# A change to a kernel

A Trainium2 kernel in raw Bass for eight cores. Each change is traced through the code before it is run; then its result is given, and at the end why.

## The inputs

From the reference program:

~~~python
D_MODEL = 1024
BATCH = 8
SEQ = 2048
DEPTH = 1
N_HEADS = 8
HEAD_DIM = 128
ATTN_WIDTH = N_HEADS * HEAD_DIM
CONV_WIDTH = D_MODEL
CONV_K = 3
MOBA_BLOCK = 256
MOBA_TOPK = 3
QUERY_CHUNK = 64
D_FF = 2816
LN_EPS = 1e-5
ALPHA = (2.0 * DEPTH) ** 0.25
BETA = (8.0 * DEPTH) ** -0.25
SPLITS = (ATTN_WIDTH, 2 * ATTN_WIDTH, 3 * ATTN_WIDTH,
          3 * ATTN_WIDTH + CONV_WIDTH, 3 * ATTN_WIDTH + 2 * CONV_WIDTH,
          3 * ATTN_WIDTH + 3 * CONV_WIDTH)
PROJ_COLS = 3 * ATTN_WIDTH + 3 * CONV_WIDTH + 2 * D_MODEL
def setup_inputs(seed: int = 0) -> dict:
    key = jax.random.key(seed)
    ks = jax.random.split(key, 20)
    nrm = jax.random.normal
    L = DEPTH
    x = nrm(ks[0], (BATCH, SEQ, D_MODEL), jnp.float32)
    ffn1_w_up = nrm(ks[1], (L, D_MODEL, 2 * D_FF), jnp.float32) * D_MODEL ** -0.5
    ffn1_w_down = nrm(ks[2], (L, D_FF, D_MODEL), jnp.float32) * (D_FF ** -0.5 * BETA)
    ln1_g = 1.0 + 0.02 * nrm(ks[3], (L, D_MODEL), jnp.float32)
    ln1_b = 0.02 * nrm(ks[4], (L, D_MODEL), jnp.float32)
    col_scale = jnp.ones((PROJ_COLS,), jnp.float32).at[2 * ATTN_WIDTH:3 * ATTN_WIDTH].set(BETA)
    w_in = nrm(ks[5], (L, D_MODEL, PROJ_COLS), jnp.float32) * D_MODEL ** -0.5 * col_scale
    b_gate = 0.1 * nrm(ks[6], (L, 2 * D_MODEL), jnp.float32)
    conv_w = nrm(ks[7], (L, CONV_K, CONV_WIDTH), jnp.float32) * CONV_K ** -0.5
    conv_b = 0.02 * nrm(ks[8], (L, CONV_WIDTH), jnp.float32)
    w_proj_attn = nrm(ks[9], (L, ATTN_WIDTH, D_MODEL), jnp.float32) * ATTN_WIDTH ** -0.5
    w_proj_conv = nrm(ks[10], (L, CONV_WIDTH, D_MODEL), jnp.float32) * CONV_WIDTH ** -0.5
    w_out = nrm(ks[11], (L, D_MODEL, D_MODEL), jnp.float32) * (D_MODEL ** -0.5 * BETA)
    ln2_g = 1.0 + 0.02 * nrm(ks[12], (L, D_MODEL), jnp.float32)
    ln2_b = 0.02 * nrm(ks[13], (L, D_MODEL), jnp.float32)
    ffn2_w_up = nrm(ks[14], (L, D_MODEL, 2 * D_FF), jnp.float32) * D_MODEL ** -0.5
    ffn2_w_down = nrm(ks[15], (L, D_FF, D_MODEL), jnp.float32) * (D_FF ** -0.5 * BETA)
    ln3_g = 1.0 + 0.02 * nrm(ks[16], (L, D_MODEL), jnp.float32)
    ln3_b = 0.02 * nrm(ks[17], (L, D_MODEL), jnp.float32)
    return {"x": x, "ffn1_w_up": ffn1_w_up, "ffn1_w_down": ffn1_w_down,
            "ln1_g": ln1_g, "ln1_b": ln1_b, "w_in": w_in, "b_gate": b_gate,
            "conv_w": conv_w, "conv_b": conv_b, "w_proj_attn": w_proj_attn,
            "w_proj_conv": w_proj_conv, "w_out": w_out, "ln2_g": ln2_g, "ln2_b": ln2_b,
            "ffn2_w_up": ffn2_w_up, "ffn2_w_down": ffn2_w_down,
            "ln3_g": ln3_g, "ln3_b": ln3_b}
~~~

## The kernel

This version passes the check below. Parts that the changes do not touch are left out, as marked.

~~~python
from contextlib import ExitStack
import numpy as np
import concourse.bass as bass
import concourse.mybir as mybir
from concourse.bass_utils import run_bass_kernel_spmd
F32 = mybir.dt.float32
BF16 = mybir.dt.bfloat16
ALU = mybir.AluOpType
AF = mybir.ActivationFunctionType
AX = mybir.AxisListType
D = 1024
S = 2048
T = 512
NT = S // T
DFF = 2816
NJ = DFF // 128
NH = 8
ALPHA = 2.0 ** 0.25
LN_EPS = 1e-5
EPS_S = LN_EPS / (ALPHA * ALPHA)
C_FFN = 0.5 / ALPHA
C_MIX = 1.0 / ALPHA
SCALE = 128 ** -0.5
NSLOT = 7
NEG = -1.0e30
STAGES = ("U1", "D1", "K", "Q", "V", "C", "GP", "W", "U2", "D2")
STAGE_BLOCKS = {"U1": 352, "D1": 176, "K": 64, "Q": 64, "V": 64, "C": 192, "GP": 256, "W": 64, "U2": 352, "D2": 176}
# ... lines 28 to 32 left out
PANELS = _n
GP_ORDER = [("GA", 0, 0), ("GA", 0, 1)]
# ... lines 35 to 38 left out
GP_POS = {k: i for i, k in enumerate(GP_ORDER)}
def blocks_of(unit):
    kind = unit[0]
# ... lines 42 to 48 left out
    if kind in ("K", "Q", "W"):
# ... lines 50 to 55 left out
    if kind in ("GA", "PP"):
# ... lines 57 to 59 left out
def panel_key(unit, i):
    stage, blocks = blocks_of(unit)
    late = unit[0] == "D" and unit[1:3] == (2, 2) and unit[3] >= 8 - HELD
    return stage, unit[1], blocks[i] // 16, late
def pack_weights(inp):
    w_in = inp["w_in"][0]
    out = np.empty((PANELS, 128, 16, 128), np.float32)
    def put(stage, blk, sub):
        out[STAGE_PANEL0[stage] + blk // 16, :, blk % 16, :] = sub
    def group(stage, b0, W, col0, nk):
        for k in range(nk):
            put(stage, b0 + k, W[k * 128:(k + 1) * 128, col0:col0 + 128])
# ... lines 72 to 87 left out
    for c in range(8):
# ... lines 89 to 91 left out
        for u in range(2):
            group("GP", 8 * GP_POS["GA", c, u], w_in, 6144 + 1024 * u + c * 128, 8)
            W = inp["w_proj_attn" if u == 0 else "w_proj_conv"][0]
            group("GP", 8 * GP_POS["PP", c, u], W, c * 128, 8)
    return out.reshape(-1)
def pack_vec(inp):
    def col(v):
        return np.asarray(v, np.float32).reshape(-1, 128).T
    parts = [col(inp["ln1_g"][0]), col(inp["ln1_b"][0]), col(inp["ln2_g"][0]), col(inp["ln2_b"][0]),
             col(inp["ln3_g"][0]), col(inp["ln3_b"][0]), col(inp["b_gate"][0]),
             col(inp["conv_w"][0][0]), col(inp["conv_w"][0][1]), col(inp["conv_w"][0][2]),
             col(inp["conv_b"][0])]
    return np.ascontiguousarray(np.concatenate(parts, axis=1))
NV = 96
V_LN = [(0, 8), (16, 24), (32, 40)]
V_BG = 48
V_CW = (64, 72, 80)
V_CB = 88
NCST = 256 + 64
# ... lines 111 to 124 left out
def tanh_form(t, w, j):
    return (t, w) not in ((0, 1), (3, 2)) and ((t, w) != (1, 1) or j >= 8)
def bare(t, li):
    return t == 3 and li > 0
def rows_of(t):
    return [(h, s) for h in range(NH) for s in range(4)]
def row_chunks(t, s):
    return 4 * t + s + 1
def row_pieces(t, s):
    n = 128 * row_chunks(t, s)
    return [(k, min(512, n - k)) for k in range(0, n, 512)]
def row_exps(t, s):
    n = 128 * row_chunks(t, s)
    if t < 2:
        return [(0, n, 0, 0)]
    last = 512 * (len(row_pieces(t, s)) - 1)
    return [(k, min(256, n - k), k // 256, 0 if k < last else 1) for k in range(0, n, 256)]
def exp_of(t, s, p):
    return max(i for i, (k, n, _, _) in enumerate(row_exps(t, s)) if k < 512 * p + 512)
def score_parts(t, s):
    n = len(row_pieces(t, s))
    return (range(0, n), range(0)) if n <= 2 else (range(0, n - 1), range(n - 1, n))
def together(t):
    return (4, 4, 2, 1)[t]
def turned_at(t, h, s):
    if t == 0:
        return 2048 * (h % 2), 512, 128 * s
    if t == 3:
        return 2048 * (s % 2), 128, 0
    w = 128 * together(t)
    return 0, w, 128 * (s % together(t))
def turns_of(t, s):
    n = row_chunks(t, s)
    return [range(c, min(c + 8, n)) for c in range(0, n, 8)]
def stage_ffn(t, w):
    out = [("U", t, w, j, u) for j in range(NJ) for u in range(2)]
    return out + [("D", t, w, n, part) for n in range(8) for part in range(2)]
def with_norm(units, t, li, at, step, rows=True):
    pieces = {at: [("LM", t, li)], at + 1: [("LR", t, li)]}
    for c in range(8):
        pieces.setdefault(at + 2 + c * step, []).append(("LX", t, li, c))
        if rows:
            pieces[at + 2 + c * step].append(("LF", t, li, c))
    out = []
    for i, x in enumerate(units):
        out += pieces.pop(i, []) + [x]
    for i in sorted(pieces):
        out += pieces[i]
    return out
HELD = 4
def mixed(convs, ups):
    out = []
    convs, ups = list(convs), list(ups)
    step = max(1, len(ups) // max(1, len(convs)))
    while convs or ups:
        out += convs[:1] + ups[:step]
        convs, ups = convs[1:], ups[step:]
    return out
def fill_of(t):
    convs = [("C", t, c, p) for c in range(8) for p in range(3)]
    def ups(tt, w, j0=0):
        return [("U", tt, w, j, u) for j in range(j0, NJ) for u in range(2)]
    def downs(tt, w, n0=0, n1=8):
        return [("D", tt, w, n, part) for n in range(n0, n1) for part in range(2)]
    if t == 0:
        return mixed(convs[:8], ups(1, 1, 8)) + mixed(convs[8:], downs(1, 1))
    if t == 3:
        return mixed(convs, ups(2, 2)) + downs(2, 2, 0, 8 - HELD)
    out = mixed(convs[:12], ups(t - 1, 2)) + downs(t - 1, 2)
    return out + with_norm(mixed(convs[12:], ups(t + 1, 1)), t - 1, 2, 2, 4) + downs(t + 1, 1)
def stage_rows(t):
    rows = rows_of(t)
    fill = fill_of(t)
    weight = [11 if u[0] == "D" else 0 if u[0][0] == "L" else 8 for u in fill]
    total = sum(weight)
    done = 0
    out = []
    def turned(p, half):
        if half and len(turns_of(t, p[2])) == 1:
            return []
        return [("T",) + p + (half,), (("TD",) if half == 0 else ("TA",)) + p]
    def product(p):
        if t == 3:
            return [("PV",) + p, ("DV",) + p]
        g = together(t)
        return [("PV",) + p, ("AO", t, p[1], p[2] // g)] if p[2] % g == g - 1 else []
    def back(p):
        if t < 3:
            return []
        return [("OT",) + p] + ([("AO", t, p[1], p[2] // 2)] if p[2] % 2 == 1 else [])
    def scaled(p):
        return [("SC",) + p] if t < 3 else []
    p = pp = None
    for r, (h, s) in enumerate(rows):
        mine = []
        while fill and (done < total * (r + 1) / len(rows) or fill[0][0][0] == "L"):
            done += weight.pop(0)
            mine.append(fill.pop(0))
        row = (t, h, s)
        n = len(mine)
        cuts = (n + 2) // 3, (2 * n + 2) // 3
        if t in (0, 3) and any(u[0] == "D" for u in mine):
            cuts = 0, 1 if t == 0 else 2
        A, B, C = mine[:cuts[0]], mine[cuts[0]:cuts[1]], mine[cuts[1]:]
        out += [("S",) + row + (0,), ("S",) + row + (1,), ("RM",) + row + (0,), ("RM",) + row + (1,)]
        if t == 3:
            out += A + (turned(p, 0) if p else []) + (product(pp) if pp else []) + [("EX",) + row + (0,), ("EX",) + row + (1,)]
            out += [("E" if kept_back(u) else "EV",) + u for u in A] + B + (turned(p, 1) if p else []) + (back(pp) if pp else []) + C
            pp, p = p, row
            continue
        out += A + (product(pp) if pp else []) + [("EX",) + row + (0,), ("EX",) + row + (1,)]
        out += turned(p, 0) if p else []
        out += (scaled(row) if t == 0 else []) + B + (back(pp) if pp else [])
        out += turned(p, 1) if p else []
        out += (scaled(row) if t > 0 else []) + C
        pp, p = p, row
    last = [product(pp) + turned(p, 0), back(pp) + turned(p, 1), product(p), back(p)]
    return out + fill, last
def kept_back(u):
    return u[0] == "D" or (u[0] == "C" and u[3] == 1)
def plan():
    out = stage_ffn(0, 1)
    out += with_norm([("U", 1, 1, j, u) for j in range(8) for u in range(2)], 0, 0, 3, 1, False)
    for t in range(NT):
        kqv = [("K", t, h) for h in range(NH)] + [("Q", t, h) for h in range(NH)]
        kqv += [("V", t, i, sp) for i in range(4) for sp in range(2)]
        if t >= 2:
            kqv.append(("GS", t))
        if t > 0:
            kqv = with_norm(kqv, t - 1, 1, 3, 2)
        else:
            for c in range(8):
                kqv.insert(9 + 2 * c, ("LF", 0, 0, c))
        out += kqv
        rows, last = stage_rows(t)
        out += [("X", t)] + rows + [("X", None)]
        gp = [(k, t, c, u) for (k, c, u) in GP_ORDER]
        tail = []
        for x in last:
            tail += x + [gp.pop(0)]
        if t < 3:
            gp = with_norm(gp, t + 1, 0, 0, 2)
        out += tail + gp
        if t == 3:
            out += [("PL",)]
        out += [("W", t, n) for n in range(8)]
    held = [("D", 2, 2, n, part) for n in range(8 - HELD, 8) for part in range(2)]
    out += with_norm(held, 3, 1, 2, 0, False) + [("E",) + u for u in held]
    units = stage_ffn(3, 2)
    last = []
    for i, x in enumerate(units):
        last += [x] + ([("LF", 3, 1, (i - 3) // 2)] if 3 <= i < 19 and i % 2 else []) + ([("PL",)] if i == 2 * NJ - 1 else [])
    out += with_norm(last, 2, 2, 32, 2)
    out += [("LM", 3, 2), ("LR", 3, 2)] + [(k, 3, 2, c) for c in range(8) for k in ("LX", "LF")]
    return out
PLAN = plan()
TAKEN = {x[1:] for x in PLAN if x[0] == "E"}
TAKEN_V = {x[1:] for x in PLAN if x[0] in ("E", "EV")}
PANEL_FEED = []
PANEL_NO = {}
PANEL_END = {}
for _u in PLAN:
    _stage, _blocks = blocks_of(_u)
    for _i in range(len(_blocks)):
        _key = panel_key(_u, _i)
        if _key not in PANEL_NO:
            PANEL_NO[_key] = len(PANEL_FEED)
            PANEL_FEED.append(_key)
        PANEL_END[PANEL_NO[_key]] = (_u, _i)
class Signals:
    def __init__(self, nc, es, names, table):
        self.handle = {k: es.enter_context(nc.semaphore(k)) for k in names}
        self.count = dict.fromkeys(names, 0)
        self.known = table
        self.values = {}
    def sig(self, name, *key):
        self.count[name] += 1
        self.values[(name,) + key] = self.count[name]
        return self.handle[name], 1
    def landed(self, name, *key):
        self.count[name] += 16
        self.values[(name,) + key] = self.count[name]
        return self.handle[name], 16
    def at(self, name, *key):
        if self.known is None:
            return self.handle[name], 1
        return self.handle[name], self.known[(name,) + key]
SIGNALS = ["mm", "silu", "gh", "hid", "resid", "sq", "acc", "lnd", "xc", "msq", "rstd", "xhat", "xbn", "xfn", "kt", "ks", "km", "qv",
           "vva", "vvd", "gsel", "bmax", "negm", "bias", "expp", "psc", "ta", "td", "rec", "dv", "ao", "cvh", "halo_in", "ub",
           "halo_out", "tapa", "tap", "co", "sga", "gy", "mrg", "setup", "cons", "lntab", "xca", "xcd", "xfl", "vecl", "identl", "tril", "pastl"] + \
          ["xbl%d" % t for t in range(1, NT)] + ["xq%d" % c for c in range(8)] + ["slot%d" % i for i in range(NSLOT)] + \
          ["spw%d" % c for c in range(8)] + ["rl%d" % c for c in range(8)] + ["st%d" % c for c in range(8)]
def build_program(table):
    nc = bass.Bass("TRN2", target_bir_lowering=False)
    xT = nc.dram_tensor("xT", [D, S], F32, kind="ExternalInput").ap()
    wpk = nc.dram_tensor("wpk", [PANELS * 128 * 2048], F32, kind="ExternalInput").ap()
    vecd = nc.dram_tensor("vec", [128, NV], F32, kind="ExternalInput").ap()
    cstd = nc.dram_tensor("cst", [128, NCST], F32, kind="ExternalInput").ap()
    outT = nc.dram_tensor("outT", [D, S], F32, kind="ExternalOutput").ap()
    spill = [nc.dram_tensor("spill%d" % t, [8, 128, T], F32).ap() for t in range(NT)]
    xTv = xT.rearrange("(c p) s -> p c s", p=128)
    oTv = outT.rearrange("(c p) s -> p c s", p=128)
    with ExitStack() as es:
        def sb(name, shape, dt):
            return es.enter_context(nc.sbuf_tensor(name, shape, dt))
        G = Signals(nc, es, SIGNALS, table)
        sig, at, landed = G.sig, G.at, G.landed
        KT = sb("KT", [128, NH * S], BF16)
        VV = sb("VV", [128, S // 128, NH, 130], BF16)
        xf = sb("xf", [128, 8 * T], F32)
        xb = [sb("xb%d" % i, [128, 8, T], BF16) for i in range(2)]
        hF = sb("hF", [128, 24, T], BF16)
        qa = sb("qa", [128, NH, T], BF16)
        co = sb("co", [128, 8, T], BF16)
        ring = [sb("ring%d" % i, [128, 2048], BF16) for i in range(NSLOT)]
        P = [sb("P%d" % i, [128, S], BF16) for i in range(2)]
        PT = sb("PT", [128, 4096], BF16)
# ... lines 342 to 355 left out
        epst = sb("epst", [128, 2], F32)
# ... lines 357 to 367 left out
        scr = es.enter_context(nc.psum_tensor("scr", [128, 4 * T], F32))
        pbk = [scr[:, i * T:(i + 1) * T] for i in range(4)] + [es.enter_context(nc.psum_tensor("pb%d" % i, [128, T], F32)) for i in range(4, 8)]
# ... lines 370 to 374 left out
        def pt(t, h, s, c, n=1):
            o, w, q = turned_at(t, h, s)
            return PT[:, o + c * w:o + (c + n) * w].rearrange("p (c q) -> p c q", q=w)[:, :, q:q + 128]
        prod = pbk[5][:, 0:129]
        def scores_at(t, h, s, k0, n):
            o = T * ((4 * h + s) % 2) if t == 0 else 0
            return scr[:, o + k0:o + k0 + n]
        def kt(h):
            return KT[:, h * S:(h + 1) * S]
        def xfc(t, li, c):
            base = xf3 if t == 3 and li > 0 else xf
            return base[:, c * T:(c + 1) * T]
        def back(t, c):
            return xf3[:, c * T:(c + 1) * T] if t == 3 else hF[:, 8 + 2 * c:10 + 2 * c, :].rearrange("p a s -> p (a s)").bitcast(F32)
        def accs(t, li):
            if t == 3 and li > 0:
                return late[:, 0:T], late[:, T:2 * T]
            return acc1[:, :], acc2[:, :]
        def merged(t, c):
            return hF[:, c, :] if t < 3 else xb[0][:, c, :]
        def sq(n):
            return tb[2 + n % 2]
        def stat_after(src):
            kind, t, w = src
            return (t, 1) if kind == "W" else (t, 0 if w == 1 else 2)
        bank_of = {}
        freed_by = {}
        def take_bank(key, b, *freed):
            before = freed_by.get(b, ())
            freed_by[b] = freed
            bank_of[key] = b
            return b, before
        panel_freed = {}
        @block.tensor
        def _(e):
            banks = {"n": 0, "all": [0, 1, 2, 3, 6, 7]}
            def any_bank(key, *freed):
                b = banks["all"][banks["n"] % len(banks["all"])]
                banks["n"] += 1
                return take_bank(key, b, *freed)
            def open_bank(before):
                for f in before:
                    e.wait_ge(*at(*f))
            here = {"panel": -1}
            def weight(unit, i):
                blk = blocks_of(unit)[1][i]
                gi = PANEL_NO[panel_key(unit, i)]
                if gi == 0 and unit == ("U", 0, 1, 0, 0):
                    if i == 0:
                        e.wait_ge(*at("slot0", 0, "front"))
                elif here["panel"] != gi:
                    e.wait_ge(*at("slot%d" % (gi % NSLOT), gi))
                    here["panel"] = gi
                return gi, ring[gi % NSLOT], (blk % 16) * 128
            def group(unit, b, rhs, first=None, opens=True, closes=True):
                _, blocks = blocks_of(unit)
                last = len(blocks) - 1
                for i in range(len(blocks)):
                    gi, w, c0 = weight(unit, i)
                    if first:
                        first(i)
                    ins = e.matmul(pbk[b][:, :], lhsT=w[:, c0:c0 + 128], rhs=rhs(i), start=(opens and i == 0), stop=(closes and i == last),
                                   skip_group_check=not (opens and closes))
                    if i == last:
                        ins.then_inc(*sig("mm", *unit))
                    if PANEL_END[gi] == (unit, i):
                        if i < last:
                            ins.then_inc(*sig("mm", "panel", gi))
                            panel_freed[gi] = ("mm", "panel", gi)
                        else:
                            panel_freed[gi] = ("mm",) + unit
            def up(t, w, j, u):
# ... lines 447 to 454 left out
                if j == 0 and u == 0:
                    if w == 1 and t == 0:
                        def first(k):
                            e.wait_ge(*at("xca" if k % 2 == 0 else "xcd", k))
                    elif w == 1:
                        e.wait_ge(*at("xbl%d" % t))
                    else:
                        def first(k):
                            e.wait_ge(*at("xbn", t, 1, k))
                group(unit, b, lambda k: xb[t % 2][:, k, :], first)
            def down(t, w, n, part):
                unit = ("D", t, w, n, part)
# ... lines 467 to 469 left out
                else:
                    b = bank_of[unit] = bank_of["D", t, w, n, 0]
                def first(k):
                    if n == 0 and part == 1 and k >= 8:
                        e.wait_ge(*at("hid", t, w, 11 + k))
                if n == 0:
                    e.wait_ge(*at("hid", t, w, 10 + 8 * part))
                group(unit, b, lambda k: hF[:, 11 * part + k, :], first, part == 0, part == 1)
            def norm_sums(t, li):
                a1, a2 = accs(t, li)
                for m, a in enumerate((a1, a2)):
                    b, before = any_bank(("LM", t, li, m), (("xc", t, li, 7) if bare(t, li) else ("lnd", t, li, "nmr")) if m == 0 else ("lnd", t, li, "var"))
                    open_bank(before)
                    e.wait_ge(*at("acc", t, li, 7, m))
                    e.matmul(pbk[b][:, :], lhsT=onesf[:], rhs=a, start=True, stop=True).then_inc(*sig("mm", "LM", t, li, m))
            def keys(t, h):
                unit = ("K", t, h)
                b, before = any_bank(unit, ("kt", t, h), ("ks", t, h))
                open_bank(before)
                def first(k):
                    if h == 0:
                        e.wait_ge(*at("xbn", t, 0, k))
                group(unit, b, lambda k: xb[t % 2][:, k, :], first)
            def queries(t, h):
                unit = ("Q", t, h)
                b, before = any_bank(unit, ("qv", t, h))
                open_bank(before)
                group(unit, b, lambda k: xb[t % 2][:, k, :])
# ... lines 498 to 511 left out
            def gate_scores(t):
                b, before = any_bank(("GS", t), ("gsel", t, "Gm"))
                open_bank(before)
                e.wait_ge(*at("qv", t, NH - 1))
                e.wait_ge(*at("km", t))
                ins = None
                for sub in range(4):
                    for h in range(NH):
                        j = sub * 8 + h
                        ins = e.matmul(pbk[b][:, j * 8:(j + 1) * 8], lhsT=qa[:, h, sub * 128:(sub + 1) * 128],
                                       rhs=kmT[:, h, :], start=True, stop=True)
                ins.then_inc(*sig("mm", "GS", t))
            def scores(t, h, s, half):
                if (h, s, half) == (0, 0, 0):
                    e.wait_ge(*at("qv", t, NH - 1))
                    e.wait_ge(*at("kt", t, NH - 1))
                    if t == 0:
                        e.wait_ge(*at("identl"))
                        e.wait_ge(*at("tril"))
                pieces = row_pieces(t, s)
                q = qa[:, h, s * 128:(s + 1) * 128]
# ... lines 533 to 557 left out
            def weighted(t, h, s):
                r = 4 * h + s
                g = together(t)
                if (t, r) == (3, 0):
                    e.wait_ge(*at("setup", "vones"))
                if r == g - 1:
                    e.wait_ge(*at("vva", t, 3))
# ... lines 565 to 584 left out
            def turn_back(t, h, s):
                e.wait_ge(*at("dv", t, h, s))
                e.transpose(pback[:, (s % 2) * 128:(s % 2) * 128 + 128], ob[s % 2][:], identb[:]).then_inc(*sig("mm", "OT", t, h, s))
            def conv(t, c, p):
                unit = ("C", t, c, p)
                b, before = any_bank(unit, (("cvh", t, c), ("ub", t, c), ("co", t, c))[p])
                open_bank(before)
                group(unit, b, lambda k: xb[t % 2][:, k, :])
            def gate(t, c, u):
                unit = ("GA", t, c, u)
                b, before = any_bank(unit, ("sga", t, c, u))
                open_bank(before)
                group(unit, b, lambda k: xb[t % 2][:, k, :])
            def project(t, c, u):
                unit = ("PP", t, c, u)
                b, before = any_bank(unit, ("gy", t, c, u))
                open_bank(before)
                def first(k):
                    if c == 0:
                        e.wait_ge(*(at("ao", t, k, 0 if t < 2 else 1) if u == 0 else at("co", t, k)))
                group(unit, b, lambda k: (qa if u == 0 else co)[:, k, :], first)
            def out_proj(t, n):
                unit = ("W", t, n)
                b, before = any_bank(unit, ("resid", "W", t, 0, n))
                open_bank(before)
                def first(k):
                    if n == 0:
                        e.wait_ge(*at("mrg", t, k))
                group(unit, b, lambda k: merged(t, k), first)
            e.wait_ge(*at("setup", "ones"))
            for x in PLAN:
                kind = x[0]
                if kind == "U":
                    up(*x[1:])
                elif kind == "D":
                    down(*x[1:])
                elif kind == "LM":
                    norm_sums(*x[1:])
                elif kind == "K":
                    keys(*x[1:])
                elif kind == "Q":
                    queries(*x[1:])
                elif kind == "V":
                    values(*x[1:])
                elif kind == "GS":
                    gate_scores(*x[1:])
                elif kind == "X":
# ... lines 632 to 649 left out
        def _(e):
            free = {}
            def wait_free(buf):
                if buf in free:
                    e.wait_ge(*at(*free[buf]))
            def up_gate(t, w, j):
                i = j % 2
                e.wait_ge(*at("mm", "U", t, w, j, 0))
                wait_free(("tb", i))
                free["tb", i] = ("hid", t, w, j)
                pb = pbk[bank_of["U", t, w, j, 0]]
                if tanh_form(t, w, j):
                    e.activation(out=tb[i][:], in_=pb[:, :], func=AF.Tanh, scale=0.5).then_inc(*sig("silu", t, w, j))
                else:
                    e.activation(out=tb[i][:], in_=pb[:, :], func=AF.Silu).then_inc(*sig("silu", t, w, j))
            def square(kind, t, w, n):
                _, li = stat_after((kind, t, w))
                e.wait_ge(*at("resid", kind, t, w, n))
                wait_free(("tb", 2 + n % 2))
                free["tb", 2 + n % 2] = ("acc", t, li, max(1, n), 1)
                e.activation(out=sq(n)[:], in_=xfc(t, li, n), func=AF.Square).then_inc(*sig("sq", t, li, n))
            def norm_scale(t, li):
                a1, a2 = accs(t, li)
                e.wait_ge(*at("mm", "LM", t, li, 0))
                e.activation(out=a1, in_=pbk[bank_of["LM", t, li, 0]][:, :], func=AF.Square).then_inc(*sig("msq", t, li))
                e.wait_ge(*at("lnd", t, li, "var"))
                e.activation(out=a2, in_=a2, func=AF.Ln, bias=epst[:, 0:1], scale=1.0).then_inc(*sig("rstd", t, li, 0))
                e.wait_ge(*at("rstd", t, li, 0))
                e.activation(out=a2, in_=a2, func=AF.Exp, scale=-0.5).then_inc(*sig("rstd", t, li, 1))
            def norm_out(t, li, c):
                g0, b0 = V_LN[li]
                x = xfc(t, li, c)
                e.wait_ge(*at("xhat", t, li, c, 1))
                e.activation(out=xb[t % 2][:, c, :], in_=x, func=AF.Identity, bias=vec[:, b0 + c:b0 + c + 1],
                             scale=vec[:, g0 + c:g0 + c + 1]).then_inc(*sig("xbn", t, li, c))
            def norm_rows(t, li, c):
                g0, b0 = V_LN[li]
                x = xfc(t, li, c)
                e.wait_ge(*at("xhat", t, li, c, 1))
                if li < 2:
                    e.wait_ge(*at("xbn", t, li, c))
                e.activation(out=x, in_=x, func=AF.Identity, bias=vec[:, b0 + c:b0 + c + 1],
                             scale=vec[:, g0 + c:g0 + c + 1]).then_inc(*sig("xfn", t, li, c))
            def keys(t, h):
                e.wait_ge(*at("mm", "K", t, h))
                e.copy(out=kt(h)[:, t * T:(t + 1) * T], in_=pbk[bank_of["K", t, h]][:, :]).then_inc(*sig("kt", t, h))
            def values(t, i):
                e.wait_ge(*at("mm", "V", t, i, 0))
                e.copy(out=VV[:, 4 * t:4 * t + 2, 2 * i:2 * i + 2, 0:128],
                       in_=pbk[bank_of["V", t, i, 0]][:, :].rearrange("p (a h b) -> p a h b", a=2, h=2)).then_inc(*sig("vva", t, i))
            def exps(t, h, s, half):
# ... lines 701 to 703 left out
                if r >= 2 and half == 0:
                    ph, ps = rows[r - 2]
                    e.wait_ge(*at("mm", "T", t, ph, ps, len(turns_of(t, ps)) - 1))
                for i, (k0, n, blk, part) in enumerate(row_exps(t, s)):
                    if part == half:
# ... lines 709 to 715 left out
            def turn(t, h, s):
                n = len(turns_of(t, s)[1])
                e.wait_ge(*at("mm", "T", t, h, s, 1))
                e.copy(out=pt(t, h, s, 8, n), in_=pturn[:, 0:n * 128].rearrange("p (c q) -> p c q", q=128)).then_inc(*sig("ta", t, h, s))
            def turned_back(t, h, j):
                if t < 3:
                    g = together(t)
                    e.wait_ge(*at("mm", "PV", t, h, g * j + g - 1))
                    e.copy(out=qa[:, h, 128 * g * j:128 * g * (j + 1)], in_=pbk[5][:, 0:128 * g]).then_inc(*sig("ao", t, h, j))
                    return
                e.wait_ge(*at("mm", "OT", t, h, 2 * j + 1))
                e.copy(out=qa[:, h, j * 256:(j + 1) * 256], in_=pback[:, :]).then_inc(*sig("ao", t, h, j))
            def conv(t, c, p):
# ... lines 729 to 734 left out
                elif p == 1:
                    wait_free(("ub", c % 2))
                    free["ub", c % 2] = ("tap", t, c, 0)
                    if t > 0:
                        e.wait_ge(*at("halo_out", t - 1, c))
                    else:
                        e.wait_ge(*at("setup", "halo"))
                    e.copy(out=u[:, 0:2], in_=uhalo[:, c, :]).then_inc(*sig("halo_in", t, c))
                    e.wait_ge(*at("ub", t, c))
                    wait_free("sa")
                    free["sa"] = ("co", t, c)
                    e.activation(out=sa[:], in_=u[:, 2:T + 2], func=AF.Identity, bias=vec[:, V_CB + c:V_CB + c + 1],
                                 scale=vec[:, V_CW[2] + c:V_CW[2] + c + 1]).then_inc(*sig("tapa", t, c))
                    e.wait_ge(*at("halo_in", t, c))
                    e.copy(out=uhalo[:, c, :], in_=u[:, T:T + 2]).then_inc(*sig("halo_out", t, c))
            def gate(t, c, u):
                i = (2 * c + u) % 4
                e.wait_ge(*at("mm", "GA", t, c, u))
                wait_free(("tb", i))
                free["tb", i] = ("mrg", t, c)
                e.activation(out=tb[i][:], in_=pbk[bank_of["GA", t, c, u]][:, :], func=AF.Tanh,
                             bias=hb[:, 8 * u + c:8 * u + c + 1], scale=0.5).then_inc(*sig("sga", t, c, u))
            for c in range(0, 8, 2):
                e.wait_ge(*at("xq%d" % c))
                e.copy(out=xb[0][:, c, :], in_=xf[:, c * T:(c + 1) * T]).then_inc(*sig("xca", c))
            e.wait_ge(*at("vecl"))
            e.wait_ge(*at("setup", "eps"))
            e.wait_ge(*at("cons", "hb"))
            for x in PLAN:
                if x in TAKEN:
                    continue
                if x[0] == "E":
                    x = x[1:]
                kind = x[0]
                if kind == "U" and x[4] == 0:
                    up_gate(*x[1:4])
                elif kind == "D" and x[4] == 1:
                    square("D", x[1], x[2], x[3])
                elif kind == "W":
                    square("W", x[1], 0, x[2])
                elif kind == "PL":
                    e.activation(out=epst[:, 1:2], in_=epst[:, 0:1], func=AF.Ln).then_inc(*sig("lntab"))
                elif kind == "LM":
                    norm_scale(*x[1:])
                elif kind == "LX" and x[2] < 2:
                    norm_out(*x[1:])
                elif kind == "LF":
                    norm_rows(*x[1:])
                elif kind == "K":
                    keys(*x[1:])
                elif kind == "V" and x[3] == 0:
                    values(*x[1:3])
                elif kind == "EX":
# ... lines 788 to 797 left out
        def _(e):
# ... lines 799 to 814 left out
            def add_square(t, li, n):
                _, a2 = accs(t, li)
                if n == 0:
                    return
                e.wait_ge(*at("sq", t, li, n))
                if n == 1:
                    e.tensor_tensor(out=a2, in0=sq(0)[:], in1=sq(1)[:], op=ALU.add).then_inc(*sig("acc", t, li, 1, 1))
                else:
                    e.wait_ge(*at("acc", t, li, n - 1, 1))
                    e.tensor_tensor(out=a2, in0=a2, in1=sq(n)[:], op=ALU.add).then_inc(*sig("acc", t, li, n, 1))
            def resid(kind, t, w, n):
# ... lines 826 to 835 left out
                else:
                    key, coef = ("D", t, w, n, 1), (0.5 * C_FFN if tanh_form(t, w, NJ - 1) else C_FFN)
                    e.wait_ge(*at("mm", *key))
                    e.wait_ge(*((at("xfl", t) if t > 0 else at("xq%d" % n)) if w == 1 else at("xfn", t, 1, n)))
                e.scalar_tensor_tensor(out=x, in0=pbk[bank_of[key]][:, :], scalar=coef, in1=old, op0=ALU.mult,
                                       op1=ALU.add).then_inc(*sig("resid", kind, t, w, n))
# ... lines 842 to 852 left out
            def centre(t, li, c):
                x = xfc(t, li, c)
                e.tensor_tensor(out=x, in0=x, in1=pbk[bank_of["LM", t, li, 0]][:, :], op=ALU.subtract).then_inc(*sig("xc", t, li, c))
            def norm_stats(t, li):
                a1, a2 = accs(t, li)
                e.wait_ge(*at("msq", t, li))
                if bare(t, li):
                    e.wait_ge(*at("mm", "LM", t, li, 0))
                    centre(t, li, 0)
                    centre(t, li, 1)
                e.wait_ge(*at("mm", "LM", t, li, 1))
                e.tensor_tensor(out=a2, in0=pbk[bank_of["LM", t, li, 1]][:, :], in1=a1,
                                op=ALU.subtract).then_inc(*sig("lnd", t, li, "var"))
# ... lines 866 to 868 left out
            def norm_shift(t, li):
                if bare(t, li):
                    return
                a1, a2 = accs(t, li)
                e.wait_ge(*at("rstd", t, li, 1))
                e.scalar_tensor_tensor(out=a1, in0=pbk[bank_of["LM", t, li, 0]][:, :], scalar=-1.0, in1=a2, op0=ALU.mult,
                                       op1=ALU.mult).then_inc(*sig("lnd", t, li, "nmr"))
# ... lines 876 to 891 left out
            def keys(t, h):
                e.wait_ge(*at("kt", t, h))
                e.tensor_reduce(out=ksum[:, h, 2 * t:2 * t + 2],
                                in_=pbk[bank_of["K", t, h]][:, :].rearrange("p (a b) -> p a b", a=2),
                                axis=AX.X, op=ALU.add).then_inc(*sig("ks", t, h))
            def key_means(t):
                e.wait_ge(*at("ks", t, NH - 1))
                if t == 0:
                    e.wait_ge(*at("setup", "km"))
                e.tensor_scalar(out=kmT[:, :, 2 * t:2 * t + 2], in0=ksum[:, :, 2 * t:2 * t + 2], scalar1=1.0 / 256.0,
                                scalar2=None, op0=ALU.mult).then_inc(*sig("km", t))
            def queries(t, h):
                e.wait_ge(*at("mm", "Q", t, h))
                e.tensor_scalar(out=qa[:, h, :], in0=pbk[bank_of["Q", t, h]][:, :], scalar1=SCALE, scalar2=None,
                                op0=ALU.mult).then_inc(*sig("qv", t, h))
            def values(t, i):
                e.wait_ge(*at("mm", "V", t, i, 1))
                e.tensor_copy(out=VV[:, 4 * t + 2:4 * t + 4, 2 * i:2 * i + 2, 0:128],
                              in_=pbk[bank_of["V", t, i, 1]][:, :].rearrange("p (a h b) -> p a h b", a=2, h=2)).then_inc(*sig("vvd", t, i))
            def select(t):
                e.wait_ge(*at("mm", "GS", t))
                if t == 2:
                    e.wait_ge(*at("pastl"))
                e.tensor_tensor(out=Gm[:].rearrange("p (a h b) -> p a h b", h=8, b=8),
                                in0=pbk[bank_of["GS", t]][:, 0:256].rearrange("p (a h b) -> p a h b", h=8, b=8),
# ... lines 917 to 927 left out
            def row_max(t, h, s, half):
# ... lines 929 to 931 left out
                if t < 2:
                    if half == 0:
                        e.wait_ge(*at("mm", "S", t, h, s, last))
                        e.tensor_reduce(out=negm[i][:, 0:1], in_=scores_at(t, h, s, 0, keys), axis=AX.X, op=ALU.max,
                                        negate=True).then_inc(*sig("bias", t, h, s))
                    return
                nb = len(row_exps(t, s))
                if half == 0:
                    e.wait_ge(*at("mm", "S", t, h, s, last - 1))
                    e.tensor_reduce(out=bm[i][:, 0:2 * last], in_=scores_at(t, h, s, 0, 512 * last).rearrange("p (a b) -> p a b", b=256),
                                    axis=AX.X, op=ALU.max).then_inc(*sig("bmax", t, h, s, 0))
                    return
                e.wait_ge(*at("mm", "S", t, h, s, last))
                k0 = 512 * last
                full = (keys - k0) // 256
# ... lines 947 to 964 left out
            def turn(t, h, s):
                n = len(turns_of(t, s)[0])
                e.wait_ge(*at("mm", "T", t, h, s, 0))
                e.tensor_copy(out=pt(t, h, s, 0, n), in_=pturn[:, 0:n * 128].rearrange("p (c q) -> p c q", q=128)).then_inc(*sig("td", t, h, s))
            def row_scale(t, h, s):
# ... lines 970 to 973 left out
                if n > 1:
                    e.tensor_reduce(out=den[i][:, 7:8], in_=den[i][:, 0:n], axis=AX.X, op=ALU.add).then_inc(*sig("rec", t, h, s, "sum"))
                    e.wait_ge(*at("rec", t, h, s, "sum"))
                    total = den[i][:, 7:8]
                e.reciprocal(out=rden[i][:], in_=total).then_inc(*sig("rec", t, h, s))
                e.wait_ge(*at("rec", t, h, s))
                w = 128 * row_chunks(t, s)
                e.tensor_scalar(out=P[i][:, 0:w], in0=P[i][:, 0:w], scalar1=rden[i][:, 0:1], scalar2=None,
                                op0=ALU.mult).then_inc(*sig("psc", t, h, s))
            def divide(t, h, s):
                e.wait_ge(*at("mm", "PV", t, h, s))
                e.reciprocal(out=rden[s % 2][:], in_=prod[:, 128:129]).then_inc(*sig("rec", t, h, s))
                e.wait_ge(*at("rec", t, h, s))
                e.tensor_scalar(out=ob[s % 2][:], in0=prod[:, 0:128], scalar1=rden[s % 2][:, 0:1], scalar2=None,
                                op0=ALU.mult).then_inc(*sig("dv", t, h, s))
            def conv(t, c, p):
                u = ub[c % 2]
                if p == 1:
# ... lines 992 to 994 left out
                    if pt >= 0:
                        e.wait_ge(*at("halo_out", pt, pc))
                    e.tensor_tensor(out=u[:, 2:T + 2], in0=sh[:], in1=pbk[bank_of["C", t, c, 1]][:, :],
                                    op=ALU.mult).then_inc(*sig("ub", t, c))
                elif p == 2:
                    e.wait_ge(*at("tapa", t, c))
                    e.scalar_tensor_tensor(out=sa[:], in0=u[:, 1:T + 1], scalar=vec[:, V_CW[1] + c:V_CW[1] + c + 1],
                                           in1=sa[:], op0=ALU.mult, op1=ALU.add).then_inc(*sig("tap", t, c, 1))
                    e.wait_ge(*at("tap", t, c, 1))
                    e.scalar_tensor_tensor(out=sa[:], in0=u[:, 0:T], scalar=vec[:, V_CW[0] + c:V_CW[0] + c + 1],
                                           in1=sa[:], op0=ALU.mult, op1=ALU.add).then_inc(*sig("tap", t, c, 0))
                    e.wait_ge(*at("mm", "C", t, c, 2))
                    e.wait_ge(*at("tap", t, c, 0))
                    e.tensor_tensor(out=co[:, c, :], in0=sa[:], in1=pbk[bank_of["C", t, c, 2]][:, :],
                                    op=ALU.mult).then_inc(*sig("co", t, c))
            def project(t, c, u):
                g = tb[(2 * c + u) % 4]
                e.wait_ge(*at("mm", "PP", t, c, u))
                e.wait_ge(*at("sga", t, c, u))
                e.scalar_tensor_tensor(out=g[:], in0=g[:], scalar=1.0, in1=pbk[bank_of["PP", t, c, u]][:, :], op0=ALU.add,
                                       op1=ALU.mult).then_inc(*sig("gy", t, c, u))
                if u == 1:
                    e.wait_ge(*at("gy", t, c, 1))
                    e.tensor_tensor(out=merged(t, c), in0=tb[(2 * c) % 4][:], in1=g[:], op=ALU.add).then_inc(*sig("mrg", t, c))
            for c in range(1, 8, 2):
                e.wait_ge(*at("xq%d" % c))
                e.tensor_copy(out=xb[0][:, c, :], in_=xf[:, c * T:(c + 1) * T]).then_inc(*sig("xcd", c))
            e.wait_ge(*at("vecl"))
            e.tensor_scalar(out=hb[:], in0=vec[:, V_BG:V_BG + 16], scalar1=0.5, scalar2=None, op0=ALU.mult).then_inc(*sig("cons", "hb"))
            for x in PLAN:
                if x in TAKEN_V:
# ... lines 1026 to 1064 left out
        def _(e):
            def feed(gi):
                stage, t, p, late = PANEL_FEED[gi]
                slot = gi % NSLOT
                if gi >= NSLOT:
                    e.wait_ge(*at(*panel_freed[gi - NSLOT]))
                n = (STAGE_PANEL0[stage] + p) * 128 * 2048
                src = wpk[n:n + 128 * 2048].rearrange("(p f) -> p f", p=128)
                e.dma_start(out=ring[slot][:], in_=src).then_inc(*landed("slot%d" % slot, gi))
            def load_xb(t):
                if t >= 2:
                    e.wait_ge(*at("mm", "U", t - 2, 2, NJ - 1, 1))
                e.dma_start(out=xb[t % 2][:], in_=xTv[:, :, t * T:(t + 1) * T]).then_inc(*landed("xbl%d" % t))
            first = wpk[0:128 * 2048].rearrange("(p f) -> p f", p=128)
            e.dma_start(out=ring[0][:, 0:1024], in_=first[:, 0:1024]).then_inc(*landed("slot0", 0, "front"))
            e.wait_ge(*at("slot0", 0, "front"))
            e.dma_start(out=ring[0][:, 1024:2048], in_=first[:, 1024:2048]).then_inc(*landed("slot0", 0))
            e.memset(onesf[:], 1.0 / D).then_inc(*sig("setup", "ones"))
            e.memset(epst[:], EPS_S).then_inc(*sig("setup", "eps"))
            e.memset(uhalo[:], 0.0).then_inc(*sig("setup", "halo"))
            e.memset(kmT[:], 0.0).then_inc(*sig("setup", "km"))
            e.memset(VV[:, :, :, 128:130], 1.0).then_inc(*sig("setup", "vones"))
            for gi in range(1, NSLOT):
                feed(gi)
            e.dma_start(out=identb[:], in_=cstd[:, 0:128]).then_inc(*landed("identl"))
            e.dma_start(out=trineg[:], in_=cstd[:, 128:256]).then_inc(*landed("tril"))
            for gi in range(NSLOT, len(PANEL_FEED)):
                feed(gi)
                if PANEL_FEED[gi] == ("U1", 0, 14, False):
# ... lines 1094 to 1098 left out
        def _(e):
            def norm_row(t, c):
                return xfc(t, 0, c)
            def store_row(t, c):
                e.wait_ge(*at("xfn", t, 2, c))
                e.dma_start(out=oTv[:, c, t * T:(t + 1) * T], in_=xfc(t, 2, c)).then_inc(*landed("st%d" % c, t))
            def load_x(t):
                e.dma_start(out=xf[:].rearrange("p (c s) -> p c s", c=8), in_=xTv[:, :, t * T:(t + 1) * T]).then_inc(*landed("xfl", t))
            def spill_out(t):
                for c in range(8):
                    e.wait_ge(*at("xfn", t, 0, c))
                    e.dma_start(out=spill[t][c], in_=norm_row(t, c)).then_inc(*landed("spw%d" % c, t))
            def spill_in(t):
                for c in range(8):
                    e.wait_ge(*at("spw%d" % c, t))
                    e.dma_start(out=back(t, c), in_=spill[t][c]).then_inc(*landed("rl%d" % c, t))
            for c in range(8):
                e.dma_start(out=xf[:, c * T:(c + 1) * T], in_=xTv[:, c, 0:T]).then_inc(*landed("xq%d" % c))
            e.dma_start(out=vec[:], in_=vecd).then_inc(*landed("vecl"))
            e.dma_start(out=past[:].rearrange("p a b c -> p (a b c)"), in_=cstd[:, 256:320]).then_inc(*landed("pastl"))
            spill_out(0)
            for c in range(8):
                e.wait_ge(*at("spw%d" % c, 0))
            load_x(1)
            for t in range(1, NT):
                e.wait_ge(*at("mm", "D", t, 1, 7, 1))
                spill_in(t - 1)
                spill_out(t)
                if t + 1 < NT:
# ... lines 1128 to 1132 left out
            h, s = rows_of(3)[-1]
            e.wait_ge(*at("mm", "S", 3, h, s, len(row_pieces(3, s)) - 1))
            spill_in(3)
            for t in (2, 3):
# ... lines 1137 to 1141 left out
def build_nc():
    _, table = build_program(None)
    nc, again = build_program(table)
    assert again == table
    return nc
_CACHE = {}
def kernel(**inputs):
    x = np.asarray(inputs["x"], np.float32)
    B = x.shape[0]
# ... lines 1151 to 1163 left out
~~~

## The check

Each version is built for the chip and then run in the instruction-level simulator with its race detector on. The run must end, and the outputs must be finite and agree with the reference within bounds. A version can fail by a data race, a semaphore race, a deadlock, NaN or inf, wrong values, a read of memory that it has not written, or a refusal by the build. The simulator fills memory that was never written with NaN and refuses most reads of bytes that still belong to an earlier tile.

## Change 1, to the kernel above

~~~diff
--- before.py
+++ after.py
@@ -160,7 +160,7 @@
     out = [("U", t, w, j, u) for j in range(NJ) for u in range(2)]
     return out + [("D", t, w, n, part) for n in range(8) for part in range(2)]
 def with_norm(units, t, li, at, step, rows=True):
-    pieces = {at: [("LM", t, li)], at + 1: [("LR", t, li)]}
+    pieces = {at: [("LM", t, li)], at + 1: [("LR", t, li)] + [("PT",)] * (t < 3 and (t, li) != (2, 2))}
     for c in range(8):
         pieces.setdefault(at + 2 + c * step, []).append(("LX", t, li, c))
         if rows:
@@ -195,7 +195,7 @@
 def stage_rows(t):
     rows = rows_of(t)
     fill = fill_of(t)
-    weight = [11 if u[0] == "D" else 0 if u[0][0] == "L" else 8 for u in fill]
+    weight = [11 if u[0] == "D" else 0 if u[0][0] == "L" or u[0] == "PT" else 8 for u in fill]
     total = sum(weight)
     done = 0
     out = []
@@ -217,19 +217,25 @@
     p = pp = None
     for r, (h, s) in enumerate(rows):
         mine = []
-        while fill and (done < total * (r + 1) / len(rows) or fill[0][0][0] == "L"):
+        while fill and (done < total * (r + 1) / len(rows) or fill[0][0][0] == "L" or fill[0][0] == "PT"):
             done += weight.pop(0)
             mine.append(fill.pop(0))
         row = (t, h, s)
+        norms = [u for u in mine if u[0][0] == "L" or u[0] == "PT"]
+        mine = [u for u in mine if u not in norms]
         n = len(mine)
         cuts = (n + 2) // 3, (2 * n + 2) // 3
         if t in (0, 3) and any(u[0] == "D" for u in mine):
             cuts = 0, 1 if t == 0 else 2
-        A, B, C = mine[:cuts[0]], mine[cuts[0]:cuts[1]], mine[cuts[1]:]
+        A, B, C = mine[:cuts[0]], mine[cuts[0]:cuts[1]], mine[cuts[1]:] + norms
         out += [("S",) + row + (0,), ("S",) + row + (1,), ("RM",) + row + (0,), ("RM",) + row + (1,)]
         if t == 3:
             out += A + (turned(p, 0) if p else []) + (product(pp) if pp else []) + [("EX",) + row + (0,), ("EX",) + row + (1,)]
-            out += [("E" if kept_back(u) else "EV",) + u for u in A] + B + (turned(p, 1) if p else []) + (back(pp) if pp else []) + C
+            if r == len(rows) - 1:
+                kept, A2 = [("E",) + u for u in A + B + C if u not in norms], []
+            else:
+                kept, A2 = [], [("E" if kept_back(u) else "EV",) + u for u in A]
+            out += A2 + B + (turned(p, 1) if p else []) + (back(pp) if pp else []) + C
             pp, p = p, row
             continue
         out += A + (product(pp) if pp else []) + [("EX",) + row + (0,), ("EX",) + row + (1,)]
@@ -238,7 +244,7 @@
         out += turned(p, 1) if p else []
         out += (scaled(row) if t > 0 else []) + C
         pp, p = p, row
-    last = [product(pp) + turned(p, 0), back(pp) + turned(p, 1), product(p), back(p)]
+    last = [product(pp) + turned(p, 0), back(pp) + turned(p, 1) + (kept if t == 3 else []), product(p), back(p)]
     return out + fill, last
 def kept_back(u):
     return u[0] == "D" or (u[0] == "C" and u[3] == 1)
@@ -249,7 +255,7 @@
         kqv = [("K", t, h) for h in range(NH)] + [("Q", t, h) for h in range(NH)]
         kqv += [("V", t, i, sp) for i in range(4) for sp in range(2)]
         if t >= 2:
-            kqv.append(("GS", t))
+            kqv.insert(2 * NH + 2, ("GS", t))
         if t > 0:
             kqv = with_norm(kqv, t - 1, 1, 3, 2)
         else:
@@ -261,7 +267,7 @@
         gp = [(k, t, c, u) for (k, c, u) in GP_ORDER]
         tail = []
         for x in last:
-            tail += x + [gp.pop(0)]
+            tail += [gp.pop(0)] + x if t == 3 else x + [gp.pop(0)]
         if t < 3:
             gp = with_norm(gp, t + 1, 0, 0, 2)
         out += tail + gp
@@ -311,7 +317,7 @@
         return self.handle[name], self.known[(name,) + key]
 SIGNALS = ["mm", "silu", "gh", "hid", "resid", "sq", "acc", "lnd", "xc", "msq", "rstd", "xhat", "xbn", "xfn", "kt", "ks", "km", "qv",
            "vva", "vvd", "gsel", "bmax", "negm", "bias", "expp", "psc", "ta", "td", "rec", "dv", "ao", "cvh", "halo_in", "ub",
-           "halo_out", "tapa", "tap", "co", "sga", "gy", "mrg", "setup", "cons", "lntab", "xca", "xcd", "xfl", "vecl", "identl", "tril", "pastl"] + \
+           "halo_out", "tapa", "tap", "co", "sga", "gy", "mrg", "setup", "front", "cons", "lntab", "xca", "xcd", "xfl", "vecl", "identl", "tril", "pastl"] + \
           ["xbl%d" % t for t in range(1, NT)] + ["xq%d" % c for c in range(8)] + ["slot%d" % i for i in range(NSLOT)] + \
           ["spw%d" % c for c in range(8)] + ["rl%d" % c for c in range(8)] + ["st%d" % c for c in range(8)]
 def build_program(table):
@@ -421,7 +427,7 @@
                 gi = PANEL_NO[panel_key(unit, i)]
                 if gi == 0 and unit == ("U", 0, 1, 0, 0):
                     if i == 0:
-                        e.wait_ge(*at("slot0", 0, "front"))
+                        e.wait_ge(*at("front"))
                 elif here["panel"] != gi:
                     e.wait_ge(*at("slot%d" % (gi % NSLOT), gi))
                     here["panel"] = gi
@@ -480,6 +486,8 @@
                 for m, a in enumerate((a1, a2)):
                     b, before = any_bank(("LM", t, li, m), (("xc", t, li, 7) if bare(t, li) else ("lnd", t, li, "nmr")) if m == 0 else ("lnd", t, li, "var"))
                     open_bank(before)
+                    if (t, li, m) == (0, 0, 0):
+                        e.wait_ge(*at("setup", "ones"))
                     e.wait_ge(*at("acc", t, li, 7, m))
                     e.matmul(pbk[b][:, :], lhsT=onesf[:], rhs=a, start=True, stop=True).then_inc(*sig("mm", "LM", t, li, m))
             def keys(t, h):
@@ -611,7 +619,6 @@
                     if n == 0:
                         e.wait_ge(*at("mrg", t, k))
                 group(unit, b, lambda k: merged(t, k), first)
-            e.wait_ge(*at("setup", "ones"))
             for x in PLAN:
                 kind = x[0]
                 if kind == "U":
@@ -754,6 +761,8 @@
                 free["tb", i] = ("mrg", t, c)
                 e.activation(out=tb[i][:], in_=pbk[bank_of["GA", t, c, u]][:, :], func=AF.Tanh,
                              bias=hb[:, 8 * u + c:8 * u + c + 1], scale=0.5).then_inc(*sig("sga", t, c, u))
+            for c in range(1, 8, 2):
+                e.dma_start(out=xf[:, c * T:(c + 1) * T], in_=xTv[:, c, 0:T]).then_inc(*landed("xq%d" % c))
             for c in range(0, 8, 2):
                 e.wait_ge(*at("xq%d" % c))
                 e.copy(out=xb[0][:, c, :], in_=xf[:, c * T:(c + 1) * T]).then_inc(*sig("xca", c))
@@ -772,6 +781,8 @@
                     square("D", x[1], x[2], x[3])
                 elif kind == "W":
                     square("W", x[1], 0, x[2])
+                elif kind == "PT":
+                    e.activation(out=epst[:, 1:2], in_=epst[:, 0:1], func=AF.Tanh).then_inc(*sig("lntab"))
                 elif kind == "PL":
                     e.activation(out=epst[:, 1:2], in_=epst[:, 0:1], func=AF.Ln).then_inc(*sig("lntab"))
                 elif kind == "LM":
@@ -1076,8 +1087,7 @@
                     e.wait_ge(*at("mm", "U", t - 2, 2, NJ - 1, 1))
                 e.dma_start(out=xb[t % 2][:], in_=xTv[:, :, t * T:(t + 1) * T]).then_inc(*landed("xbl%d" % t))
             first = wpk[0:128 * 2048].rearrange("(p f) -> p f", p=128)
-            e.dma_start(out=ring[0][:, 0:1024], in_=first[:, 0:1024]).then_inc(*landed("slot0", 0, "front"))
-            e.wait_ge(*at("slot0", 0, "front"))
+            e.dma_start(out=ring[0][:, 0:1024], in_=first[:, 0:1024]).then_inc(*landed("front"))
             e.dma_start(out=ring[0][:, 1024:2048], in_=first[:, 1024:2048]).then_inc(*landed("slot0", 0))
             e.memset(onesf[:], 1.0 / D).then_inc(*sig("setup", "ones"))
             e.memset(epst[:], EPS_S).then_inc(*sig("setup", "eps"))
@@ -1112,7 +1122,7 @@
                 for c in range(8):
                     e.wait_ge(*at("spw%d" % c, t))
                     e.dma_start(out=back(t, c), in_=spill[t][c]).then_inc(*landed("rl%d" % c, t))
-            for c in range(8):
+            for c in range(0, 8, 2):
                 e.dma_start(out=xf[:, c * T:(c + 1) * T], in_=xTv[:, c, 0:T]).then_inc(*landed("xq%d" % c))
             e.dma_start(out=vec[:], in_=vecd).then_inc(*landed("vecl"))
             e.dma_start(out=past[:].rearrange("p a b c -> p (a b c)"), in_=cstd[:, 256:320]).then_inc(*landed("pastl"))
~~~

### Trace

1. The hunks, in diff order.
 - `with_norm`: adds `("PT",)` after `LR` when `t < 3` and not (2,2).
 - `stage_rows`: PT gets weight 0, is drained like L items, and all norm items move to the end of the row (`C = ... + norms`).
 - Last row of tile 3: ACT/DVE handling of its fill units is deferred as `kept`, placed in `last[1]`.
 - `plan`: `GS` goes to index 18 of `kqv`. For t=3 the tail puts each gate unit before its attention piece.
 - Semaphore `front` is new, and the Pool wait between the halves of panel 0 is removed.
 - Tensor's `setup ones` wait moves to LM (0,0,0).
 - ACT issues the odd `xq` loads into `xf`; SP keeps the even ones.
 - ACT gains a Tanh into `epst[:, 1:2]` with signal `lntab`.

2. PT as an instruction. It reads `epst[:, 0:1]` and writes `epst[:, 1:2]`, both SBUF fp32, as the existing `PL` does. ACT passes `e.wait_ge(*at("setup", "eps"))` before the PLAN loop, so the Pool memset of both columns is ordered. Nobody reads column 1 and nobody waits on `lntab`. Could two PTs be an unordered write pair? Between two of them lies another norm: `norm_scale` waits `mm LM`, tensor's LM waits `acc ... 7`, DVE's last add waits `sq`, and ACT issues that square after the earlier PT. The ACT queue is strict FIFO, and that chain returns to ACT before the second write. The repeated `lntab` key overwrites one table entry equally in both builds. `blocks_of` is partly left out; `PL`, `LM` and `X` pass through it too, so it must give something for kinds without weights, though its last line is not shown.

3. Moving norms to the row end, t=1 and t=2. Does a fill unit now sit where it needs a later norm? Weights: 24 convs × 8 + 88 ups × 8 + 32 downs × 11 = 192 + 704 + 352 = 1248, or 39 per row. The first part is 448 + 176 = 624 = 16 × 39, so row 15 ends exactly there. Row 16 (target 663) takes u0, u1 (640), LM, u2 (648), LR, PT, u3 (656), LX0, LF0, u4 (664). All five norm items are in this one row, so LM, LR, PT, LX0, LF0 become adjacent after u4.

4. Banks around LM. LM takes two banks, freed by `lnd nmr` and `lnd var`. If LR fell in a later row than LM, a unit between them could wait for `nmr` while DVE waits for that unit. Step 3 puts LR directly after LM, so DVE reaches `norm_shift` with no matmul unit in between. The list of banks during attention is in left-out lines, but the new order needs fewer banks between LM and LR than the old one, where u2 stood between them.

5. Can `D(t+1,1)` now precede `LF(t-1,2,7)`? The residual waits `xfl`, loaded after stores that wait `xfn`, so such an order would be a cycle on ACT. LX7/LF7 sit before unit index 4 + 4·7 = 32 of 56, leaving 24 units of weight 8 before the first down. A row takes about five units, so LF7 stays several rows ahead. The other direction holds as well: `D(t-1,2,7,1)` is in row 15 and LM in row 16.

6. Last row of t=3: how many units have deferred evacuation? Total is 192 + 352 + 88 = 632, 19.75 per row. The downs end at 555, 566, 577, 588, 599, 610, 621, 632. Row 30 (612.25) takes up to 621; row 31 takes one unit, `("D",2,2,3,1)`. Cuts are `0, 2`, so A and C are empty and B is that unit. `kept` is one E item. Its bank was already opened by part 0, so no tensor unit in the row waits on the deferral.

7. Tail order becomes GA(3,0,0); PV/DV of row 30's predecessor, T/TD; GA(3,0,1); OT, T/TA, kept; gp[2]; PV/DV; gp[3]; OT/AO. Danger: if GA(3,0,0) or GA(3,0,1) takes the bank of D(2,2,3), it waits `resid D 2 2 3`. DVE reaches that only after TD, whose transposes tensor issues after GA(3,0,0). That would be a cycle.

8. Bank count, if `banks["n"]` keeps counting and the starting list `[0, 1, 2, 3, 6, 7]` returns at `("X", None)`. Calls before it, one per U and V unit assumed: U 7·44 = 308; D 48 + 4 = 52; LM 9·2 = 18; K, Q, V 96; GS 2; C 96; GA/PP 96; W 24. The sum is 692, and 692 mod 6 = 2. GA(3,0,0) gets bank 2, GA(3,0,1) bank 3, gp[2] bank 6, gp[3] bank 7. For tile 3 the scores span `scr` banks 0–3, so D(2,2,3) is plausibly in 6 or 7, reached only after kept. A reset of n would give banks 0 and 1, also safe. The `X` branch is left out, so this stays a residual risk. Banks 2 and 3 need the last row's exps, which precede the gates on ACT.

9. Is gp[3] a `PP`? `project` with c=0, u=0 waits `ao` 3, 7, 1, which comes from the final OT/AO; a PP(0,0) at gp[3] would now be stuck, where before it followed `back(p)`. gp[2] preceded `back(p)` in the passing code, so it is not PP(0,0). `GP_ORDER` starts with both gates of column 0, and `tb[(2c+u) % 4]` has room for two columns, which fits both gates of column 1 at gp[2] and gp[3]. The four filling lines are left out; this is likely, not shown.

10. tb after deferral. `square("D",2,2,3)` uses tb[3]; GA(3,0,0) and GA(3,0,1) use tb[0], tb[1], issued earlier. If gp[3] is GA(3,1,1), it needs `acc 2 2 3 1` through `free`, with the square before it on ACT. DVE reaches `resid` at kept after TD/TA-side work whose matmuls tensor has already issued. Square order n=2 then n=3 is unchanged, and the remaining held downs come later.

11. GS at index 18 follows all K, all Q and two V units. Tensor waits `qv` 7 and `km`; `key_means` needs only `ks` 7. Its call site is left out; it serves t=0 and 1, which have no GS, so it is not at GS. A call at the last V would now block, but a call beside K or Q closes. `select` writes Gm after tile t-1's attention in either place.

12. `front`. Pool posts `landed("front")` = 16, tensor waits it before blocks 0–7, which lie in columns 0–1023. The other half posts slot0 = 16, and the next unit finds `here["panel"]` at -1, so it waits `slot0`. Two DMAs in flight on separate semaphores: this is the Trainium skill's rule of one semaphore per in-flight slot, so neither wait can be met by the wrong transfer. Refill `feed(7)` waits a matmul that follows both waits.

13. `setup ones`: `onesf` is read in the printed code only by `norm_sums`, and (0,0,0) is its first use; the count is 1, first of the Pool memsets. Other tensor uses of setup, such as `vones`, carry their own wait.

14. Odd `xq`. ACT issues plain fp32 copies, legal on that queue by the Trainium skill's page on DMA, since no cast occurs. Each `xq%d` has a single increment of 16. DVE waits `xq%d` before its copy, and `resid` waits it before overwriting. `load_x(1)` follows `spw` and `xfn` of every chunk.

15. Weighing. No printed line yields a certain failure. The riskiest new access is GA(3,0,0) taking a bank ahead of the deferred residual; the count 692 mod 6 = 2 puts it on bank 2, away from 6 and 7. Remaining risks are deadlocks hidden in left-out lines (`X`, `GP_ORDER`, the `key_means` call). The forecast is a pass, with deadlock the next likeliest.

Verdict before the run: it passes the check (chance of passing: 77 in 100).

### Result

The version passed the check. It also gave the right result on a Trainium2 chip.

## Why change 1 passed

A near version failed with a semaphore race:

~~~text
SemaphoreRace: PE (I-46) waits for semaphore $162 slot0 >= 16, which can be met by Pool (I-19732) (incremented it to 16) and also by Pool (I-19733) (incremented it to 32): on hardware the wait may pass after either.
~~~

From that version to this one (the hunks that bear on the fault; 3 others are left out):

~~~diff
--- before.py
+++ after.py
@@ -312,5 +318,5 @@
 SIGNALS = ["mm", "silu", "gh", "hid", "resid", "sq", "acc", "lnd", "xc", "msq", "rstd", "xhat", "xbn", "xfn", "kt", "ks", "km", "qv",
            "vva", "vvd", "gsel", "bmax", "negm", "bias", "expp", "psc", "ta", "td", "rec", "dv", "ao", "cvh", "halo_in", "ub",
-           "halo_out", "tapa", "tap", "co", "sga", "gy", "mrg", "setup", "cons", "lntab", "xca", "xcd", "xfl", "vecl", "identl", "tril", "pastl"] + \
+           "halo_out", "tapa", "tap", "co", "sga", "gy", "mrg", "setup", "front", "cons", "lntab", "xca", "xcd", "xfl", "vecl", "identl", "tril", "pastl"] + \
           ["xbl%d" % t for t in range(1, NT)] + ["xq%d" % c for c in range(8)] + ["slot%d" % i for i in range(NSLOT)] + \
           ["spw%d" % c for c in range(8)] + ["rl%d" % c for c in range(8)] + ["st%d" % c for c in range(8)]
@@ -422,5 +428,5 @@
                 if gi == 0 and unit == ("U", 0, 1, 0, 0):
                     if i == 0:
-                        e.wait_ge(*at("slot0", 0, "front"))
+                        e.wait_ge(*at("front"))
                 elif here["panel"] != gi:
                     e.wait_ge(*at("slot%d" % (gi % NSLOT), gi))
@@ -1082,5 +1088,5 @@
                 e.dma_start(out=xb[t % 2][:], in_=xTv[:, :, t * T:(t + 1) * T]).then_inc(*landed("xbl%d" % t))
             first = wpk[0:128 * 2048].rearrange("(p f) -> p f", p=128)
-            e.dma_start(out=ring[0][:, 0:1024], in_=first[:, 0:1024]).then_inc(*landed("slot0", 0, "front"))
+            e.dma_start(out=ring[0][:, 0:1024], in_=first[:, 0:1024]).then_inc(*landed("front"))
             e.dma_start(out=ring[0][:, 1024:2048], in_=first[:, 1024:2048]).then_inc(*landed("slot0", 0))
             e.memset(onesf[:], 1.0 / D).then_inc(*sig("setup", "ones"))
~~~

The place most exposed is the start of panel 0. The change removes Pool's `e.wait_ge(*at("slot0", 0, "front"))`, which had kept the second half-load from being issued before the first had landed. With that wait gone, both halves are in flight together.

In the near version both still increment `slot0`, to 16 and to 32. Tensor's `e.wait_ge(*at("slot0", 0, "front"))` asks for 16, and the message says exactly that: PE waits for `slot0 >= 16`, "which can be met by Pool (I-19732)" and "also by Pool (I-19733)". The skill page on DMA gives the ground: transfers from one issuing engine do not complete in order, and two in flight on one semaphore let a wait pass early. The first matmuls could then read columns 0–1023 of `ring[0]` before they had landed.

Here the front half has its own semaphore: `.then_inc(*landed("front"))`, met by `e.wait_ge(*at("front"))`. The second half is the only increment behind the first `slot0` value, now 16, and the next unit waits for it because `here["panel"]` is still -1. Slot 0's refill waits for `panel_freed[0]`, signalled by a matmul behind both waits. In the kernel before the change, Pool's own wait gave this protection.

The trace in hindsight. Step 12 decided it: separate semaphores for two loads in flight. Step 7's order is right by `tail += [gp.pop(0)] + x`, but its "PV/DV of row 30's predecessor" is false, since `pp` is row 30 itself once the loop has run `pp, p = p, row`. The reason it gives for a cycle fits GA(3,0,0) only, since `turned(p, 0)`, which holds TD's transposes, stands before GA(3,0,1). Step 8's 692 recounts (308 + 52 + 18 + 96 + 2 + 96 + 96 + 24) and 692 mod 6 is 2, but it assumes, as it says, one bank per U and V unit and a count that runs on through the left-out `X` branch. Steps 2, 4, 9, 10 and 11 also leaned on left-out lines. The pass settles that no deadlock follows from the deferred residual, the gates placed first, or the earlier `GS`.

To carry over. When a wait between two DMAs that increment one semaphore is removed, check that each has its own semaphore, that every waiter asks for the full total, or that the second increment is still ordered after the first or after each wait that counts the first alone.
